# A change to a kernel

A Trainium2 kernel in Tile for eight cores. Each change is traced through the code before it is run; then its result is given, and at the end why.

## The inputs

From the reference program:

~~~python
D_MODEL = 2048
BATCH = 1
SEQ = 512
DEPTH = 1
HEAD_DIM = 64
A_HEADS = 16
A_KV_HEADS = 2
WINDOW = 128
BLOCK = 128
B_HEADS = 16
KV_RANK = 256
IDX_HEADS = 16
IDX_DIM = 64
TOPK_MAX = 256
NUM_BUCKETS = 32
MAX_DISTANCE = 128
D_FF = 5632
CONV_WIDTH = 3
EPS = 1e-6
NEG_INF = -1e30
IDX_SCALE = IDX_DIM ** -0.5 * IDX_HEADS ** -0.5
MIX_WIDTH = (A_HEADS + B_HEADS) * HEAD_DIM
A_Q = A_HEADS * HEAD_DIM
A_KV = A_KV_HEADS * HEAD_DIM
B_Q = B_HEADS * HEAD_DIM
I_Q = IDX_HEADS * IDX_DIM
IN_WIDTH = A_Q + 2 * A_KV + B_Q + KV_RANK + I_Q + IDX_DIM + IDX_HEADS
SPLIT_POINTS = (
    A_Q,
    A_Q + A_KV,
    A_Q + 2 * A_KV,
    A_Q + 2 * A_KV + B_Q,
    A_Q + 2 * A_KV + B_Q + KV_RANK,
    A_Q + 2 * A_KV + B_Q + KV_RANK + I_Q,
    A_Q + 2 * A_KV + B_Q + KV_RANK + I_Q + IDX_DIM,
)
kernel_name = "hymba_swa_dsa_convffn_adaln"
_drawn_inputs = setup_float32
def setup_float32(seed: int = 0) -> dict:
    key = jax.random.key(0)
    ks = jax.random.split(key, 20)
    f32 = jnp.float32
    nrm = lambda k, shape, s: jax.random.normal(k, shape, f32) * s
    return {
        "x": nrm(ks[0], (BATCH, SEQ, D_MODEL), 1.0),
        "c": nrm(ks[1], (BATCH, D_MODEL), 1.0),
        "w_mod": nrm(ks[2], (DEPTH, D_MODEL, 6 * D_MODEL), D_MODEL ** -0.5),
        "b_mod": nrm(ks[3], (DEPTH, 6 * D_MODEL), 0.02),
        "norm_attn": 1.0 + nrm(ks[4], (DEPTH, D_MODEL), 0.02),
        "w_in": nrm(ks[5], (DEPTH, D_MODEL, IN_WIDTH), D_MODEL ** -0.5),
        "attn_sinks": nrm(ks[6], (DEPTH, A_HEADS), 0.5),
        "kv_norm": 1.0 + nrm(ks[7], (DEPTH, KV_RANK), 0.02),
        "w_uk": nrm(ks[8], (DEPTH, B_HEADS, KV_RANK, HEAD_DIM), KV_RANK ** -0.5),
        "w_uv": nrm(ks[9], (DEPTH, B_HEADS, KV_RANK, HEAD_DIM), KV_RANK ** -0.5),
        "rel_bias": nrm(ks[10], (NUM_BUCKETS, A_HEADS + B_HEADS), 0.3),
        "w_out": nrm(ks[11], (DEPTH, MIX_WIDTH, D_MODEL), MIX_WIDTH ** -0.5),
        "norm_ffn": 1.0 + nrm(ks[12], (DEPTH, D_MODEL), 0.02),
        "w_up": nrm(ks[13], (DEPTH, D_MODEL, 2 * D_FF), D_MODEL ** -0.5),
        "conv_w": nrm(ks[14], (DEPTH, CONV_WIDTH, D_FF), CONV_WIDTH ** -0.5),
        "conv_b": nrm(ks[15], (DEPTH, D_FF), 0.02),
        "w_down": nrm(ks[16], (DEPTH, D_FF, D_MODEL), D_FF ** -0.5),
        "norm_final": 1.0 + nrm(ks[17], (D_MODEL,), 0.02),
    }
def setup_float32(seed=0):
    import zlib
    import numpy as np
    out = dict(_drawn_inputs(seed))
    spreads = {}
    factors = {'norm_attn': 5.738,
     'attn_sinks': 38.955,
     'kv_norm': 8.0,
     'norm_ffn': 4.123,
     'conv_b': 6.907,
     'norm_final': 8.224}
    for name, (base, spread) in spreads.items():
        noise = np.random.default_rng([zlib.crc32(name.encode()), seed]).standard_normal(out[name].shape)
        drawn = base * np.exp(spread * noise) if base else spread * noise
        out[name] = __import__('jax').numpy.asarray(drawn.astype(out[name].dtype))
    for name, factor in factors.items():
        out[name] = (out[name] * factor).astype(out[name].dtype)
    return out
def setup_inputs():
    return {k: jnp.asarray(v).astype(jnp.bfloat16) for k, v in setup_float32(0).items()}
~~~

## The kernel

This version passes the check below. Parts that the changes do not touch are left out, as marked.

~~~python
import math
import numpy as np
import ml_dtypes
import concourse.bass as bass
from concourse import mybir
F32 = mybir.dt.float32
F32R = mybir.dt.float32r
BF = mybir.dt.bfloat16
OP = mybir.AluOpType
AF = mybir.ActivationFunctionType
AX = mybir.AxisListType
G8 = [list(range(8))]
# ... lines 13 to 22 left out
def kernel(tc, ins, outs):
    nc = tc.nc
    pe, act, dve, pool_e, sync = nc.tensor, nc.scalar, nc.vector, nc.gpsimd, nc.sync
# ... lines 26 to 60 left out
    P = Pc.__enter__()
# ... lines 62 to 79 left out
    def psA(name, shape=(128, 512), dt=F32):
        return PS.tile(list(shape), dt, name=name, tag="A", bufs=4)
    def psB(name, shape=(128, 512), dt=F32):
        return PS.tile(list(shape), dt, name=name, tag="B", bufs=2)
    def psX(name, shape=(128, 512), dt=F32):
        return PS.tile(list(shape), dt, name=name, tag="X", bufs=2)
# ... lines 86 to 93 left out
    onesf = P.tile([128, 128], F32, name="onesf")
    mod = P.tile([128, 12], F32, name="mod")
    wuk = P.tile([128, 2, 2, 64], BF, name="wuk")
    wuv = P.tile([128, 2, 2, 64], BF, name="wuv")
    nfin = P.tile([128, 256], BF, name="nfin")
    sinkb = P.tile([128, 2], BF, name="sinkb")
# ... lines 100 to 112 left out
    snk = P.tile([128, 2], F32, name="snk")
    wukr = P.tile([128, 2, 128], F32R, name="wukr")
    mid_c = tc.sbuf_pool(name="mid", bufs=1)
    M = mid_c.__enter__()
    kia = M.tile([128, 8, 2, 64], BF, name="kia")
    qr = M.tile([128, 2, 8, 64], BF, name="qr")
    cka = M.tile([128, 8, 2, 64], F32R, name="cka")
    mka = M.tile([128, 8, 256], BF, name="mka")
    va = M.tile([128, 4, 64], BF, name="va")
    oT = [M.tile([128, 512], BF, name="oT%d" % a_) for a_ in range(2)]
    rel_t = [M.tile([128, 2, 256], F32, name="relt%d" % i, tag="relt%d" % i, bufs=1) for i in range(2)]
    junk_a, junk_d = (t_[:].rearrange("p a b -> p (a b)").bitcast(BF)[:, 0:512] for t_ in rel_t[:2])
    early_c = tc.sbuf_pool(name="early", bufs=1)
    E = early_c.__enter__()
    xs = M.tile([128, 4, 2048], BF, name="xs", tag="oga", bufs=1)
    wqi = E.tile([128, 16, 128], BF, name="wqi")
    wkw = E.tile([128, 16, 80], BF, name="wkw")
    kwh = E.tile([128, 16, 80], BF, name="kwh")
    kwl = E.tile([128, 16, 80], BF, name="kwl")
    gj = E.tile([128, 128], F32, name="gj")
    xo = E.tile([128, 16, 2, 64], BF, name="xo")
    wms = [E.tile([128, 16, 256], BF, name="wm%d" % s_) for s_ in range(2)]
    qx = E.tile([128, 16, 256], BF, name="qx")
    qih, qil = qx[:, :, 0:128], qx[:, :, 128:256]
    xT = E.tile([128, 16, 512], BF, name="xT")
    xTr = E.tile([128, 16, 512], F32R, name="xTr")
    xor_ = E.tile([128, 16, 64], F32R, name="xor_")
    wka = E.tile([128, 16, 64], BF, name="wka")
    wva = E.tile([128, 16, 64], BF, name="wva")
    wvs = E.tile([128, 16, 64], BF, name="wvs")
    vaf = E.tile([128, 2, 64], F32, name="vaf")
    vaf2 = E.tile([128, 4, 64], F32, name="vaf2")
    cmask = E.tile([128, 256], BF, name="cmask")
    onehs = E.tile([34, 640], BF, name="onehs")
    gs = E.tile([4, 640], BF, name="gs")
    qs = E.tile([128, 2, 8, 64], BF, name="qs")
    kf = E.tile([128, 64], F32, name="kf")
    S = E.tile([128, 256], F32, name="S")
    cand = E.tile([128, 128], F32, name="cand")
    wk = E.tile([128, 256], F32, name="wk")
    mx = wk[:, 0:128]
    ckf = E.tile([128, 2, 64], F32, name="ckf")
    cks = vaf[:]
    ssqp = P.tile([128, 4, 4], F32, name="ssqp")
    x_v = x_d.rearrange("(n p) d -> p n d", p=128)
    kvh = pid // 4
    def seg_load(dst, s_):
        sync.dma_start(out=dst, in_=wmod_v[:, :, bass.ds(pid * 256 + s_ * 2048, 256)])
    def gate(dst, src):
        pool_e.tensor_copy(out=dst, in_=src)
    def matvec(wt_, s_, ps_=psX):
        mp = ps_("mp", (128, 2, 2))
        for q in range(2):
            for k in range(16):
                pe.matmul(mp[:, q, :], lhsT=wt_[:, k, q * 128:(q + 1) * 128], rhs=csl[:, k, :], start=(k == 0), stop=(k == 15))
        tmp = P.tile([128, 2], F32, name="mvt%d" % s_)
        for q in range(2):
            i = s_ * 2 + q
            act.activation(out=tmp[:, q:q + 1], in_=mp[:, q, 0:1], func=AF.Identity, bias=vec1[:, i:i + 1])
            act.activation(out=mod[:, i:i + 1], in_=mp[:, q, 1:2], func=AF.Identity, bias=tmp[:, q:q + 1])
    def biascol(raw, lo_, n_, name, dup=False, scale=1.0):
        mp = psX("bp", (128, 2))
        for d in range(2 if dup else 1):
            for k in range(16):
                pe.matmul(mp[d * 64:d * 64 + n_, :], lhsT=raw[:, k, lo_:lo_ + n_], rhs=shl[:, k, :], start=(k == 0), stop=(k == 15))
        t0 = P.tile([128, 1], F32, name=name + "0")
        t = P.tile([128, 1], F32, name=name)
        act.activation(out=t0[:], in_=mp[:, 0:1], func=AF.Copy, scale=scale)
        act.activation(out=t[:], in_=mp[:, 1:2], func=AF.Identity, scale=scale, bias=t0[:])
# ... lines 182 to 196 stand in the diff
        for n in range(ntile):
            dve.tensor_scalar(out=dg[0:w, n, :], in0=identf[0:w, 0:w], scalar1=col[0:w, n:n + 1], scalar2=None, op0=OP.mult)
        for n in range(ntile):
            pe.matmul(bp_[:, n * w:(n + 1) * w], lhsT=onesf[0:w, :], rhs=dg[0:w, n, :], start=True, stop=True)
        t = E.tile([128, ntile * w], F32, name=name, tag="rbt%d" % ntile, bufs=1)
        act.copy(out=t[:], in_=bp_[:])
        return t
    def wftile(name, dt=F32R):
        return E.tile([128, 16, 128], dt, name=name, tag="wf", bufs=3)
# ... lines 206 to 214 left out
    seg_load(wms[1][:], 1)
    seg_load(wms[0][:], 0)
    dve.memset(stg[:], 0.0)
    dve.memset(onesf[:], 1.0)
    dve.tensor_copy(out=onesr[:], in_=onesf[:])
    cp = psB("cp", (128, 16), BF)
# ... lines 221 to 226 left out
    warm = psA("warm")
    def warmup(n_):
        for _ in range(n_):
            pe.matmul(warm[:, 0:256], lhsT=ident, rhs=cb[:], start=True, stop=True)
    vp1 = psB("vp1", (128, 32), BF)
    vec1 = P.tile([128, 32], F32, name="vec1")
    mp1 = psX("mp", (128, 2, 2))
    mp0 = psX("mp", (128, 2, 2))
    for mp_, w_ in ((mp1, wms[1]), (mp0, wms[0])):
# ... lines 236 to 240 left out
    for s_, mp_ in ((1, mp1), (0, mp0)):
        tmp = P.tile([128, 2], F32, name="mvt%d" % s_)
        dve.tensor_tensor(out=tmp[:], in0=mp_[:, :, 0], in1=vec1[:, s_ * 2:2 + s_ * 2], op=OP.add)
        dve.tensor_tensor(out=mod[:, s_ * 2:s_ * 2 + 2], in0=tmp[:], in1=mp_[:, :, 1], op=OP.add)
# ... lines 245 to 252 left out
    gate(wkw[0:1, 0, 0:1], m1s[0:1, 0:1])
    x_load(0)
    sync.dma_start(out=wkw[:], in_=win_v[:, :, 3584:3664])
# ... lines 256 to 261 left out
    for rt in range(2):
# ... lines 263 to 265 left out
    av = P.tile([128, 16], F32, name="av")
    shl = P.tile([128, 16, 2], BF, name="shl")
    avb = av[:].unsqueeze(2)
# ... lines 269 to 274 left out
    for ks in halves:
        dve.tensor_tensor(out=qif[:, ks, :], in0=wqi[:, ks, :], in1=avb[:, ks].to_broadcast([128, 8, 128]), op=OP.mult)
        act.copy(out=qih[:, ks, :], in_=qif[:, ks, :])
    for ks in halves:
# ... lines 279 to 281 left out
    def xT_block(q):
        for h_ in range(2):
# ... lines 284 to 288 left out
            ks = slice(q * 4 + h_ * 2, q * 4 + h_ * 2 + 2)
# ... lines 290 to 293 left out
        ks = slice(q * 4, q * 4 + 4)
# ... lines 295 to 309 left out
    for ks in halves:
        pool_e.tensor_tensor(out=kwf[:, ks, 0:80], in0=wkw[:, ks, :], in1=avb[:, ks].to_broadcast([128, 8, 80]), op=OP.mult)
# ... lines 312 to 316 left out
    for ks in halves:
        act.copy(out=kwh[:, ks, :], in_=kwf[:, ks, 0:80])
        pool_e.tensor_tensor(out=kwl[:, ks, :], in0=kwf[:, ks, 0:80], in1=kwh[:, ks, :], op=OP.subtract)
# ... lines 320 to 329 left out
    gr = psB("gr", (128, 128))
# ... lines 331 to 334 left out
    pool_e.tensor_tensor(out=wvs[:], in0=wva[:], in1=avb.to_broadcast([128, 16, 64]), op=OP.mult)
    wq3 = M.tile([128, 8192], BF, name="wq3", tag="oga", bufs=1)
    wckv = wq3[:, 0:4096].rearrange("p (k c) -> p k c", c=256)
    wqa = wq3[:, 4096:6144].rearrange("p (k c) -> p k c", c=128)
# ... lines 339 to 343 left out
    sync.dma_start(out=wckv, in_=win_v[:, :, 2304:2560])
    sync.dma_start(out=wqb, in_=win_v[:, :, bass.ds(pid * 128 + 1280, 128)])
    dve.tensor_copy(out=xTr[:, 0:4, :], in_=xT[:, 0:4, :])
    dve.scalar_tensor_tensor(out=gj[:], in0=gr[:], scalar=1.0, in1=identf, op0=OP.mult, op1=OP.mult, accum_out=stdo[:])
    st5 = P.tile([128, 5], F32, name="st5")
    rs5 = P.tile([128, 5], F32, name="rs5")
    dve.tensor_reduce(out=st5[:, 0:4], in_=ssqp[:], axis=AX.X, op=OP.add)
    dve.tensor_copy(out=st5[:, 4:5], in_=stdo[:])
    dve.tensor_scalar(out=st5[:], in0=st5[:], scalar1=1.0 / 2048, scalar2=1e-6, op0=OP.mult, op1=OP.add)
# ... lines 353 to 356 left out
    wkaf = wftile("wkaf")
    for k in range(16):
        act.activation(out=wkaf[:, k, :].rearrange("p (d c) -> p d c", d=2), in_=wka[:, k, :].unsqueeze(1).to_broadcast([128, 2, 64]), func=AF.Copy, scale=av[:, k:k + 1])
    stdB = rowbc(std, "stdB", 4, 128)
    rBo = rowbc(rsto, "rBo", 1, 64)
    dve.tensor_copy(out=xTr[:, 4:8, :], in_=xT[:, 4:8, :])
    for k_ in (2, 3):
        pool_e.tensor_copy(out=xTr[:, k_ * 4:k_ * 4 + 4, :], in_=xT[:, k_ * 4:k_ * 4 + 4, :])
    pool_e.tensor_copy(out=xor_[:], in_=xo[:, :, 0, :])
    qf = E.tile([128, 512], F32, name="qf", tag="pj", bufs=1)
    dve.scalar_tensor_tensor(out=qf[:], in0=stdB[:], scalar=bqi[:], in1=qip[:], op0=OP.mult, op1=OP.add)
    qsv = qs[:].rearrange("p x s (n i) -> p x n s i", n=4)
    qfv = qf[:].rearrange("p (n s i) -> p n s i", n=4, s=8)
    act.copy(out=qsv[:, 0], in_=qfv)
    gp, gp2 = psX("gp", (4, 512)), psX("gp2", (4, 128))
    pe.matmul(gp[:], lhsT=rel[:], rhs=onehs[:, 0:512], start=True, stop=True)
    pe.matmul(gp2[:], lhsT=rel[:], rhs=onehs[:, 512:640], start=True, stop=True)
    act.copy(out=gs[:, 0:512], in_=gp[:])
    act.copy(out=gs[:, 512:640], in_=gp2[:])
    kip = psB("kip", (128, 64))
# ... lines 377 to 381 left out
    dve.tensor_scalar(out=kf[:], in0=kf[:], scalar1=bki[:], scalar2=None, op0=OP.add)
    dve.tensor_copy(out=kis[:, 0, :], in_=kf[:])
    dve.tensor_tensor(out=kis[:, 1, :], in0=kf[:], in1=kis[:, 0, :], op=OP.subtract)
    dve.tensor_tensor(out=qsv[:, 1], in0=qfv, in1=qsv[:, 0], op=OP.subtract)
    with tc.collective(replica_groups=G8, shared_outs=[qr[:], kia[:]], sems=2) as cc:
        inc2 = cc.remote_dma_broadcast_einops(kia[:], kis[:], remote_sem=cc.sems[1], repeat="R p b t -> S p R b t")
# ... lines 388 to 402 stand in the diff
    sync.dma_start(out=xown[:], in_=x_v[:, :, bass.ds(pid * 256, 256)])
    sync.dma_start(out=nfin[:], in_=ins["norm_final"][bass.ds(pid * 256, 256)].unsqueeze(0).to_broadcast([128, 256]))
    for w in range(3):
        sync.dma_start(out=stg[w * 6:w * 6 + 5, :], in_=ins["conv_w"][0][w, bass.ds(pid * 704, 640)].rearrange("(j p) -> j p", p=128))
# ... lines 407 to 415 stand in the diff
        pool_e.tensor_tensor(out=wcf[rt][:], in0=wckv[:, :, rt * 128:(rt + 1) * 128], in1=avb.to_broadcast([128, 16, 128]), op=OP.mult)
    mone = P.tile([128, 2], F32, name="mone")
    mhalf = P.tile([128, 1], F32, name="mhalf")
# ... lines 419 to 424 stand in the diff
    rstB = stdB
    dve.reciprocal(out=rstB[:], in_=stdB[:])
    def proj(wf, ps_, ks=range(16), pp=None):
        pp = ps_("pp") if pp is None else pp
        for k in ks:
            pe.matmul(pp[:], lhsT=wf[:, k, :], rhs=xTr[:, k, :], start=(k == 0), stop=(k == 15))
        return pp
    kcv = kia[:].rearrange("p r b (n i) -> p b n r i", n=4)
    rel_t += [E.tile([128, 2, 256], F32, name="relx%d" % i, tag=("pj", "pk")[i], bufs=1) for i in range(2)]
    cnt = 0
    kap = None
    for rp in range(4):
        sps = [psA("sp%d" % j, (128, 2, 256)) for j in range(2)]
        for r2 in range(2):
            R = rp * 2 + r2
            for ti, (qx_, kx) in enumerate(((0, 0), (1, 0), (0, 1))):
                for g in range(2):
# ... lines 442 to 447 stand in the diff
            rt_ = rel_t[(rp % 2) * 2 + j]
            act.activation(out=rt_[:], in_=sps[j][:], func=AF.Relu)
            for r2 in range(2):
                h = (rp * 2 + r2) * 2 + j
# ... lines 452 to 454 left out
                else:
                    dve.scalar_tensor_tensor(out=a_[:], in0=rt_[:, r2, :], scalar=wt[:, h:h + 1], in1=(a_[:] if cnt else cmask[:]), op0=OP.mult, op1=OP.add)
                cnt += 1
    dve.tensor_tensor(out=S[:], in0=S[:], in1=wk[:], op=OP.add)
    for r in range(16):
        cur = S if r == 0 else wk
# ... lines 461 to 467 stand in the diff
            pe.matmul(ckp[:, rt, :], lhsT=xor_[:, k, :], rhs=wcf[rt][:, k, :], start=(k == 0), stop=(k == 15))
# ... lines 469 to 476 stand in the diff
    pool_e.tensor_tensor(out=css[:], in0=css[:], in1=mhalf[0:64, :], op=OP.pow)
    act.activation(out=ckn[:], in_=ckn[:], func=AF.Copy, scale=css[:])
    def proj_out(pp, b_, name, scale):
        t1 = E.tile([128, 512], F32, name=name + "1", tag="pj", bufs=1)
        t2 = E.tile([128, 512], F32, name=name + "2", tag="pk", bufs=1)
        act.copy(out=t1[:], in_=pp[:])
        pool_e.tensor_tensor(out=t2[:], in0=t1[:], in1=rstB[:], op=OP.mult)
        o = M.tile([128, 512], F32R, name=name, tag=name, bufs=1)
        act.activation(out=o[:], in_=t2[:], func=AF.Identity, bias=b_[:], scale=scale)
# ... lines 486 to 492 stand in the diff
    for rt in range(2):
        act.activation(out=kcs[:, rt, :], in_=ckt[:, rt, :], func=AF.Copy, scale=vec1[:, 30 + rt:31 + rt])
# ... lines 495 to 516 stand in the diff
    dve.tensor_reduce(out=thr[:], in_=mx, axis=AX.X, op=OP.min)
    dve.tensor_scalar(out=msk[:], in0=S[:], scalar1=thr[:], scalar2=NEG, op0=OP.is_lt, op1=OP.mult)
# ... lines 519 to 524 stand in the diff
        for n in (2 * i, 2 * i + 1):
            kb0, nk = max(n - 1, 0), (256 if n else 128)
            for j in range(2):
                o = sps[j][:, n % 2, 0:nk]
                pe.matmul(o, lhsT=qaT[j * 64:(j + 1) * 64, n * 128:(n + 1) * 128], rhs=kaT[j * 64:(j + 1) * 64, kb0 * 128:kb0 * 128 + nk], start=True, stop=False)
                pe.matmul(o, lhsT=rident, rhs=bst[:, j, 512 - nk:512], start=False, stop=True)
# ... lines 531 to 554 stand in the diff
        tpp = psX("tpA", (128, 2, 2, 128), BF)
        for j in range(2):
            for b in range(nb):
                pe.transpose(tpp[:, j, b, :], pr[:, j, b * 128:(b + 1) * 128], ident)
        pt = M.tile([128, 2, 2, 128], BF, name="ptA", tag="ptA", bufs=2)
        act.copy(out=pt[:, :, 0:nb, :], in_=tpp[:, :, 0:nb, :])
# ... lines 561 to 586 stand in the diff
    act.copy(out=vec[:], in_=vp[:])
    oga = M.tile([128, 2, 8, 512], BF, name="oga", tag="oga", bufs=1)
    early_c.__exit__(None, None, None)
    late_c = tc.sbuf_pool(name="late", bufs=1, reuse_waits="tile")
    L = late_c.__enter__()
    wua = [L.tile([128, 8, 768], BF, name="wua0")]
    actl = L.tile([128, 2, 8, 512], BF, name="actl")
    wub = [L.tile([128, 8, 640], BF, name="wub0")]
    wo = L.tile([128, 16, 256], BF, name="wo")
    wua.append(L.tile([128, 8, 768], BF, name="wua1"))
    wub.append(L.tile([128, 8, 640], BF, name="wub1"))
    wd = L.tile([128, 6, 8, 256], BF, name="wd")
    h2t = L.tile([128, 8256], BF, name="h2t")
# ... lines 600 to 602 left out
    def wus(m_, R, t_):
        return wua[m_][:, R, t_ * 128:(t_ + 1) * 128] if t_ < 6 else wub[m_][:, R, (t_ - 6) * 128:(t_ - 5) * 128]
    def wua_load(m_):
        sync.dma_start(out=wua[m_][:, :, 0:704], in_=wup_v[:, m_, :, bass.ds(pid * 704, 704)])
        sync.dma_start(out=wua[m_][:, :, 704:768], in_=wup_v[:, m_, :, bass.ds(pid * 704 + 5632 + 640, 64)])
# ... lines 608 to 613 stand in the diff
    sh2a = P.tile([128, 8, 2], F32, name="sh2a")
    m2s = P.tile([128, 2], F32, name="m2s")
    a2 = P.tile([128, 2], F32, name="a2")
    pool_e.tensor_scalar(out=a2[:], in0=mod[:, 8:10], scalar1=1.0, scalar2=None, op0=OP.add)
    pool_e.tensor_tensor(out=a2[:], in0=a2[:], in1=vec1[:, 28:30], op=OP.mult)
    pool_e.tensor_copy(out=m2s[:], in_=mod[:, 6:8])
# ... lines 620 to 622 left out
    oap = psB("oap")
    obp = psB("obp")
    sb = {}
    def b_logits(n):
        nk = (n + 1) * 128
        sb[n] = sps = [psA("sB") for j in range(2)]
        for j in range(2):
            o = sps[j][:, 0:nk]
            pe.matmul(o, lhsT=qbT[j * 64:(j + 1) * 64, n * 128:(n + 1) * 128], rhs=kBT[j * 64:(j + 1) * 64, 0:nk], start=True, stop=False)
        for j in range(2):
            pe.matmul(sps[j][:, 0:nk], lhsT=rident, rhs=bst[:, 2 + j, 512 - nk:512], start=False, stop=(n == 0))
        for j in range(2):
# ... lines 635 to 658 stand in the diff
            pt = L.tile([128, 4, 128], BF, name="ptB", tag="ptB", bufs=3)
            if j == 0:
                act.copy(out=pt[:, 0:n + 1, :], in_=tpp[:, 0:n + 1, :])
            else:
                dve.tensor_copy(out=pt[:, 0:n + 1, :], in_=tpp[:, 0:n + 1, :])
            sb["pt", n].append(pt)
    def b_pv(n):
# ... lines 666 to 696 stand in the diff
    act.copy(out=oT[1][:], in_=obp[:])
    with tc.collective(replica_groups=G8, shared_outs=[oga[:, 1]], sems=1, stream="o2") as cc:
        inc = cc.remote_dma_broadcast_einops(oga[:, 1], oT[1][:], remote_sem=cc.sems[0], repeat="R p f -> S p R f")
        cc.wait_inc(cc.sems[0], inc, acquire=[oga[:, 1]])
    shl2 = P.tile([128, 2, 8, 2], BF, name="shl2")
    s2v = sh2a[:].rearrange("p r m -> p m r")
    pool_e.tensor_copy(out=shl2[:, :, :, 0], in_=s2v)
    pool_e.tensor_tensor(out=shl2[:, :, :, 1], in0=s2v, in1=shl2[:, :, :, 0], op=OP.subtract)
    xoT = L.tile([128, 2, 512], BF, name="xoT")
    xtp = psA("xtp", (128, 2, 512), BF)
    for m_ in range(2):
        for n in range(4):
            pe.transpose(xtp[:, m_, n * 128:(n + 1) * 128], xown[:, n, m_ * 128:(m_ + 1) * 128], ident)
    act.copy(out=xoT[:], in_=xtp[:])
    mix = [psX("mix%d" % m_) for m_ in range(2)]
# ... lines 712 to 719 stand in the diff
        for t_ in range(11):
            for k in range(8):
                pe.matmul(bup[:, t_, :], lhsT=wus(m_, k, t_), rhs=shl2[:, m_, k, :], start=(k == 0), stop=(k == 7))
        t = P.tile([128, 11], F32, name="bu%d" % m_)
        act.copy(out=t[:], in_=bup[:, :, 0])
        dve.tensor_tensor(out=t[:], in0=t[:], in1=bup[:, :, 1], op=OP.add)
        return t
    x1 = L.tile([128, 2, 512], F32, name="x1")
    y1 = L.tile([128, 2, 512], BF, name="y1", tag="cnat", bufs=1)
    sq = L.tile([128, 2, 512], F32R, name="sq", tag="sq", bufs=1)
    for m_ in range(2):
        for R in range(8):
            pe.matmul(mix[m_][:], lhsT=wo[:, 8 + R, m_ * 128:(m_ + 1) * 128], rhs=oga[:, 1, R, :], start=False, stop=(R == 7))
        dve.scalar_tensor_tensor(out=x1[:, m_, :], in0=mix[m_][:], scalar=mod[:, 4 + m_:5 + m_], in1=xoT[:, m_, :], op0=OP.mult, op1=OP.add)
        act.activation(out=y1[:, m_, :], in_=x1[:, m_, :], func=AF.Copy, scale=a2[:, m_:m_ + 1])
# ... lines 735 to 737 left out
        act.activation(out=sq[:, m_, :], in_=x1[:, m_, :], func=AF.Square)
    sqr = psB("sqr", (1, 512))
# ... lines 740 to 742 left out
    act.copy(out=sqw[:], in_=sqr[:])
    sqp = psB("sqp", (128, 4))
    for n in range(4):
        pe.matmul(sqp[:, n:n + 1], lhsT=sqw[0:1, n * 128:(n + 1) * 128], rhs=onesf[0:1, 0:1], start=True, stop=True)
# ... lines 747 to 752 left out
    gate(wub[1][0:1, 0, 0:1], h2a[0:1, 1, 0, 0:1])
    wub_load(1)
# ... lines 755 to 757 left out
    actm = M.tile([128, 2, 8, 512], BF, name="actm", tag="oga", bufs=1)
    seg5 = actm[:, 1].rearrange("p r t -> p (r t)").rearrange("p (k c) -> p k c", c=256)
    seg_load(seg5, 5)
    slots = [actl[:, 0], actl[:, 1], actm[:, 0], actm[:, 1]]
# ... lines 762 to 766 left out
    def up_half(t_, m_):
        if m_ == 0:
            ups[t_] = psA("up")
# ... lines 770 to 775 left out
    dve.tensor_reduce(out=rs2t[:], in_=ssa[:].rearrange("p r n -> p n r"), axis=AX.X, op=OP.add)
    dve.tensor_scalar(out=rs2t[:], in0=rs2t[:], scalar1=1.0 / 2048, scalar2=1e-6, op0=OP.mult, op1=OP.add)
# ... lines 778 to 784 left out
    act.copy(out=rs2[:], in_=rs2p[:])
    x1t = L.tile([128, 4, 256], F32, name="x1t")
    for n2 in range(2):
# ... lines 788 to 792 left out
        act.copy(out=x1t[:, n2 * 2:n2 * 2 + 2, :], in_=xp1[:])
# ... lines 794 to 797 left out
    def biasup(lo_, hi_):
        bups = [psB("bup%d" % m_, (128, 11, 2)) for m_ in range(2)]
        for t_ in range(lo_, hi_):
# ... lines 801 to 803 left out
        sl = slice(lo_, hi_)
        act.copy(out=bu[:, sl], in_=bups[0][:, sl, 0])
        act.copy(out=but[:, sl], in_=bups[1][:, sl, 0])
        dve.tensor_tensor(out=bu[:, sl], in0=bu[:, sl], in1=bups[0][:, sl, 1], op=OP.add)
        dve.tensor_tensor(out=but[:, sl], in0=but[:, sl], in1=bups[1][:, sl, 1], op=OP.add)
        dve.tensor_tensor(out=bu[:, sl], in0=bu[:, sl], in1=but[:, sl], op=OP.add)
# ... lines 810 to 812 left out
    pool_e.tensor_tensor(out=ee[:, :, 1], in0=bu[:, 0:6], in1=vec[:, 0:6], op=OP.mult)
    pool_e.tensor_tensor(out=c2[:], in0=bu[:, 0:6], in1=vec[:, 6:12], op=OP.mult)
    pool_e.tensor_tensor(out=ee[:, :, 0], in0=ee[:, :, 1], in1=c2[:], op=OP.add)
    pool_e.tensor_tensor(out=c2[:], in0=bu[:, 0:6], in1=vec[:, 12:18], op=OP.mult)
    pool_e.tensor_tensor(out=c2[:], in0=c2[:], in1=ee[:, :, 0], op=OP.add)
    pool_e.tensor_tensor(out=c2[:], in0=c2[:], in1=vec[:, 18:24], op=OP.add)
    yp = []
    g2b = L.tile([128, 256], F32, name="g2b")
    for ji, j in enumerate(UPJ):
# ... lines 822 to 828 left out
        if ji == 2:
            matvec(seg5, 5)
            g2d = L.tile([128, 2, 128], F32, name="g2d")
            g2p = psX("g2p", (128, 256))
            for m_ in range(2):
                pool_e.tensor_scalar(out=g2d[:, m_, :], in0=identf, scalar1=mod[:, 10 + m_:11 + m_], scalar2=None, op0=OP.mult)
        if ji == 3:
            for m_ in range(2):
                pe.matmul(g2p[:, m_ * 128:(m_ + 1) * 128], lhsT=onesf[:], rhs=g2d[:, m_, :], start=True, stop=True)
            act.copy(out=g2b[:], in_=g2p[:])
            yp += [(psB if n < 2 else psX)("yp%d" % n, (128, 256)) for n in range(4)]
        if ji >= 3:
            i = ji - 3
            for R in range(8):
                for n in range(4):
                    down(UPJ[i], R, n, i == 0 and R == 0, False)
        t1 = M.tile([128, 512], F32, name="t1", tag="relt%d" % (ji % 2), bufs=1)
        dve.tensor_tensor(out=t1[:], in0=ups[j][:], in1=rs2[:], op=OP.mult)
        cw = [vec[0:w_, i * 6 + j:i * 6 + j + 1] for i in range(3)]
        cv = M.tile([128, 512], F32, name="cv", tag=("qaT", "kaT")[ji % 2], bufs=1)
        act.activation(out=cv[0:w_, :], in_=t1[0:w_, :], func=AF.Identity, scale=cw[2], bias=c2[0:w_, j:j + 1])
        asd = M.tile([128, 512], BF, name="asd", tag="prA", bufs=2)
        if j < 5:
            t2 = M.tile([128, 512], F32, name="t2", tag="qbT", bufs=1)
            dve.tensor_tensor(out=t2[:], in0=ups[j + 6][:], in1=rs2[:], op=OP.mult)
        else:
            g64 = M.tile([64, 512], F32, name="g64", tag="qbT", bufs=1)
            act.activation(out=g64[:], in_=t1[64:128, :], func=AF.Identity, bias=bu[64:128, 5:6])
        dve.scalar_tensor_tensor(out=cv[0:w_, 1:512], in0=t1[0:w_, 0:511], scalar=cw[1], in1=cv[0:w_, 1:512], op0=OP.mult, op1=OP.add)
        dve.scalar_tensor_tensor(out=cv[0:w_, 2:512], in0=t1[0:w_, 0:510], scalar=cw[0], in1=cv[0:w_, 2:512], op0=OP.mult, op1=OP.add)
        dve.tensor_tensor(out=cv[0:w_, 0:2], in0=cv[0:w_, 0:2], in1=ee[0:w_, j, :], op=OP.subtract)
        act.activation(out=cv[0:w_, :], in_=cv[0:w_, :], func=AF.Silu)
        if j < 5:
            dve.scalar_tensor_tensor(out=asd[:], in0=t2[:], scalar=bu[:, 6 + j:7 + j], in1=cv[:], op0=OP.add, op1=OP.mult)
        else:
            dve.tensor_tensor(out=asd[0:64, :], in0=cv[0:64, :], in1=g64[:], op=OP.mult)
        dst = acta[j][0:w_]
        with tc.collective(replica_groups=G8, shared_outs=[dst], sems=1, stream="u%d" % (ji % 2)) as cc:
            inc = cc.remote_dma_broadcast_einops(dst, asd[0:w_, :], remote_sem=cc.sems[0], repeat="R p f -> S p R f")
            cc.wait_inc(cc.sems[0], inc, acquire=[dst])
    x2 = L.tile([128, 4, 256], F32, name="x2", tag="sq", bufs=1)
    fj = L.tile([128, 256], F32, name="fj")
    fo = L.tile([128, 4, 129], F32, name="fo")
    fa = h2t[:].bitcast(F32).rearrange("p (n r c) -> p n r c", n=4, r=8)
    frs = P.tile([128, 4], F32, name="frs")
    def finish(n):
        f = frs[:, n:n + 1]
        dve.tensor_reduce(out=f, in_=fa[:, n, :, 128:129].rearrange("p r o -> p o r"), axis=AX.X, op=OP.add)
        pool_e.tensor_scalar(out=f, in0=f, scalar1=1.0 / 2048, scalar2=1e-6, op0=OP.mult, op1=OP.add)
        pool_e.tensor_tensor(out=f, in0=f, in1=mhalf[:], op=OP.pow)
        fs = wo[:, (n % 2) * 8:(n % 2) * 8 + 8, :]
        dve.tensor_scalar(out=fs[:, 0:4], in0=fa[:, n, 0:4, 0:128].bitcast(BF), scalar1=f, scalar2=None, op0=OP.mult)
        act.activation(out=fs[:, 4:8], in_=fa[:, n, 4:8, 0:128].bitcast(BF), func=AF.Copy, scale=f)
# ... lines 882 to 890 left out
    for n in range(4):
        dve.tensor_tensor(out=x2[:, n, :], in0=yp[n][:], in1=g2b[:], op=OP.mult)
        dve.tensor_tensor(out=x2[:, n, :], in0=x2[:, n, :], in1=x1t[:, n, :], op=OP.add)
        act.activation(out=fj[:], in_=x2[:, n, :], func=AF.Square, accum_out=fo[:, n, 128:129])
# ... lines 895 to 906 left out
~~~

## The check

Each version is built for the chip and then run in the instruction-level simulator with its race detector on. The run must end, and the outputs must be finite and agree with the reference within bounds. A version can fail by a data race, a semaphore race, a deadlock, NaN or inf, wrong values, a read of memory that it has not written, or a refusal by the build. The simulator fills memory that was never written with NaN and refuses most reads of bytes that still belong to an earlier tile. Tile gives a tile its slot at its first write; tiles of one tag take their slots in the order in which the code first writes them, while other ready work may be reordered; a deadlock over slots is found when the kernel is built. The race detector takes semaphore waits and drains, with what follows from them, as order. Queue order serves between TensorE's matmuls and transposes, except in the row-tile case below; on another engine it does not order a compute instruction's write after an earlier compute instruction's read, whatever the distance. It also counts as data races, when nothing orders them, two engines on one PSUM bank and 32-partition quadrant, reads included; two matmuls from different row tiles of one tiling mode into one bank and quadrant; and two Pool instructions in which different Q7 cores both read or both write the same 16 partitions, the cores being counted from each operand's start partition. A wait on an engine's compute instruction covers its earlier compute instructions. Most reads of SBUF or PSUM bytes last written under another tensor's name are refused, padding included.

## Change 1, to the kernel above

~~~diff
--- before.py
+++ after.py
@@ -182,15 +182,18 @@
         return t
     def biasrow(raw, lo_, n_, name):
         mp = psX("br", (2, n_))
-        for k in range(16):
-            pe.matmul(mp[:], lhsT=shl[:, k, :], rhs=raw[:, k, lo_:lo_ + n_], start=(k == 0), stop=(k == 15))
-        t0 = P.tile([2, n_], F32, name=name + "0")
-        act.copy(out=t0[:], in_=mp[:])
-        mb = psX("brb", (128, n_))
-        pe.matmul(mb[:], lhsT=onesf[0:2, :], rhs=t0[:], start=True, stop=True)
-        t = P.tile([128, n_], F32, name=name)
-        act.copy(out=t[:], in_=mb[:])
-        return t
+        def part(ks):
+            for k in ks:
+                pe.matmul(mp[:], lhsT=shl[:, k, :], rhs=raw[:, k, lo_:lo_ + n_], start=(k == 0), stop=(k == 15))
+        def done():
+            t0 = P.tile([2, n_], F32, name=name + "0")
+            act.copy(out=t0[:], in_=mp[:])
+            mb = psX("brb", (128, n_))
+            pe.matmul(mb[:], lhsT=onesf[0:2, :], rhs=t0[:], start=True, stop=True)
+            t = P.tile([128, n_], F32, name=name)
+            act.copy(out=t[:], in_=mb[:])
+            return t
+        return part, done
     def rowbc(col, name, ntile, w):
         bp_ = psX("rb", (128, ntile * w))
         dg = E.tile([128, ntile, w], F32, name=name + "d", tag="rbd%d" % ntile, bufs=1)
@@ -388,15 +391,22 @@
         inc = cc.remote_dma_broadcast_einops(qr[:], qs[:], remote_sem=cc.sems[0], rearrange="R p x S t -> S p x R t")
         cc.wait_inc(cc.sems[1], inc2, acquire=[kia[:]])
         cc.wait_inc(cc.sems[0], inc, acquire=[qr[:]])
-    bwi = biasrow(wkw, 64, 16, "bwi")
+    part, done = biasrow(wkw, 64, 16, "bwi")
+    part(range(16))
+    bwi = done()
     wip = psB("wip", (128, 16))
     for k in range(16):
         for w_ in (kwh, kwl):
             pe.matmul(wip[:], lhsT=xo[:, k].rearrange("p d t -> p (d t)"), rhs=w_[:, k, 64:80], start=(k == 0 and w_ is kwh), stop=(k == 15 and w_ is kwl))
+    bck_part, bck_done = biasrow(wckv, 0, 256, "bck")
+    bck_part(range(8))
     dve.scalar_tensor_tensor(out=wt[:], in0=bwi[:], scalar=stdo, in1=wip[:], op0=OP.mult, op1=OP.add)
     gate(wq3[0:1, 4096:4097], qs[0:1, 1, 0, 0:1])
     sync.dma_start(out=wqa, in_=win_v[:, :, bass.ds(pid * 128, 128)])
     sync.dma_start(out=gscr[:, :], in_=gs[:])
+    seg_load(wms[0][:], 2)
+    seg_load(wms[1][:], 3)
+    seg_load(qx[:], 4)
     base = gscr[:, :]
     src = bass.AP(base.tensor, 0, [[1, 128], [640, 4], [1, 512]])
     sync.dma_start(out=bst[:], in_=src)
@@ -407,9 +417,6 @@
         sync.dma_start(out=stg[w * 6 + 5:w * 6 + 6, 0:64], in_=ins["conv_w"][0][w:w + 1, bass.ds(pid * 704 + 640, 64)])
     sync.dma_start(out=stg[18:23, :], in_=ins["conv_b"][0][bass.ds(pid * 704, 640)].rearrange("(j p) -> j p", p=128))
     sync.dma_start(out=stg[23:24, 0:64], in_=ins["conv_b"][0:1, bass.ds(pid * 704 + 640, 64)])
-    seg_load(wms[0][:], 2)
-    seg_load(wms[1][:], 3)
-    seg_load(qx[:], 4)
     wcf = []
     for rt in range(2):
         wcf.append(wftile("wcf%d" % rt))
@@ -419,6 +426,8 @@
     pool_e.memset(mone[:], -1.0)
     pool_e.memset(mhalf[:], -0.5)
     pool_e.tensor_copy(out=snk[:], in_=sinkb[:])
+    snkn = P.tile([128, 2], F32, name="snkn")
+    pool_e.tensor_scalar(out=snkn[:], in0=sinkb[:], scalar1=-1.0, scalar2=None, op0=OP.mult)
     pool_e.tensor_copy(out=wukr[:], in_=wuk[:].rearrange("p r h d -> p r (h d)"))
     wqbf = wftile("wqbf")
     pool_e.tensor_tensor(out=wqbf[:], in0=wqb, in1=avb.to_broadcast([128, 16, 128]), op=OP.mult)
@@ -442,6 +451,9 @@
                     for j in range(2):
                         pe.matmul(sps[j][g * 64:(g + 1) * 64, r2, :], lhsT=qr[j * 64:(j + 1) * 64, qx_, R, :],
                                   rhs=kcv[j * 64:(j + 1) * 64, kx, 2 * g:2 * g + 2], start=(ti == 0), stop=(ti == 2))
+        if rp == 0:
+            bck_part(range(8, 16))
+            bck = bck_done()
         if rp >= 1:
             kap = proj(wkaf, psB, range((rp - 1) * 5, rp * 5 + (rp == 3)), kap)
         for j in range(2):
@@ -461,7 +473,6 @@
         dve.max(out=cand[:, r * 8:(r + 1) * 8], in_=cur[:])
         if r < 15:
             dve.match_replace(out=wk[:], in_to_replace=cand[:, r * 8:(r + 1) * 8], in_values=cur[:], imm_value=-3e38)
-    bck = biasrow(wckv, 0, 256, "bck")
     ckp = psB("ckp", (64, 2, 128))
     for rt in range(2):
         for k in range(16):
@@ -469,8 +480,11 @@
     ckn = E.tile([64, 2, 128], F32, name="ckn")
     cks = E.tile([64, 2, 128], F32, name="cks")
     css = P.tile([64, 1], F32, name="css")
+    wqaf = wftile("wqaf")
+    for k in range(7):
+        act.activation(out=wqaf[:, k, :], in_=wqa[:, k, :], func=AF.Copy, scale=av[:, k:k + 1])
+    pool_e.tensor_tensor(out=wqaf[:, 7:16], in0=wqa[:, 7:16], in1=avb[:, 7:16].to_broadcast([128, 9, 128]), op=OP.mult)
     act.activation(out=ckn[:], in_=ckp[:], func=AF.Copy, scale=rsto[0:64, :])
-    wqaf = wftile("wqaf")
     pool_e.tensor_tensor(out=ckn[:], in0=ckn[:], in1=bck[0:64, :].rearrange("p (r c) -> p r c", r=2), op=OP.add)
     act.activation(out=cks[:], in_=ckn[:], func=AF.Square, accum_out=css[:])
     pool_e.tensor_scalar(out=css[:], in0=css[:], scalar1=1.0 / 256, scalar2=1e-6, op0=OP.mult, op1=OP.add)
@@ -486,7 +500,16 @@
         return o
     bka = biascol(wka, 0, 64, "bka", dup=True)
     bqb = biascol(wqb, 0, 128, "bqb", scale=0.125)
+    kaT = proj_out(kap, bka, "kaT", 1.0)
     qbp = proj(wqbf, psA)
+    bva_part, bva_done = biasrow(wva, 0, 64, "bva")
+    bva_part(range(16))
+    vap = psB("vap", (128, 4, 64))
+    def va_proj(n):
+        for k in range(16):
+            pe.matmul(vap[:, n, :], lhsT=xT[:, k, n * 128:(n + 1) * 128], rhs=wvs[:, k, :], start=(k == 0), stop=(k == 15))
+    va_proj(0)
+    va_proj(1)
     ckt = psX("ckt", (128, 2, 64))
     for rt in range(2):
         pe.transpose(ckt[:, rt, :], ckn[:, rt, :], identf[0:64, 0:64])
@@ -495,22 +518,23 @@
     with tc.collective(replica_groups=G8, shared_outs=[cka[:]], sems=1, stream="c") as cc:
         inc = cc.remote_dma_broadcast_einops(cka[:], kcs[:], remote_sem=cc.sems[0], repeat="R p b t -> S p R b t")
         cc.wait_inc(cc.sems[0], inc, acquire=[cka[:]])
-    pool_e.tensor_tensor(out=wqaf[:], in0=wqa, in1=avb.to_broadcast([128, 16, 128]), op=OP.mult)
-    kaT = proj_out(kap, bka, "kaT", 1.0)
-    bva = biasrow(wva, 0, 64, "bva")
-    vap = psB("vap", (128, 4, 64))
-    for n in range(4):
-        for k in range(16):
-            pe.matmul(vap[:, n, :], lhsT=xT[:, k, n * 128:(n + 1) * 128], rhs=wvs[:, k, :], start=(k == 0), stop=(k == 15))
     qbT = proj_out(qbp, bqb, "qbT", 0.125)
+    va_proj(2)
+    va_proj(3)
+    bva = bva_done()
     for s_, w_ in ((2, wms[0][:]), (3, wms[1][:]), (4, qx[:])):
         matvec(w_, s_)
+    bqa = biascol(wqa, 0, 128, "bqa", scale=0.125)
+    qap = proj(wqaf, psA)
     for n in range(4):
         act.activation(out=vaf2[:, n, :], in_=vap[:, n, :], func=AF.Copy, scale=rst[:, n:n + 1])
     pool_e.tensor_tensor(out=va[:], in0=vaf2[:], in1=bva[:].unsqueeze(1).to_broadcast([128, 4, 64]), op=OP.add)
-    bqa = biascol(wqa, 0, 128, "bqa", scale=0.125)
-    qap = proj(wqaf, psA)
-    qaT = proj_out(qap, bqa, "qaT", 0.125)
+    dmy = P.tile([128, 1], F32, name="dmy")
+    act.activation(out=dmy[:], in_=mone[:, 0:1], func=AF.Exp)
+    ccv = cka[:].rearrange("p r b (n i) -> p b n r i", n=4)
+    cnat = E.tile([128, 2, 512], BF, name="cnat", tag="pk", bufs=1)
+    for rt in range(2):
+        act.copy(out=cnat[:, rt, :].rearrange("p (n r i) -> p n r i", n=4, r=8), in_=ccv[:, rt])
     mg = psX("mg", (128, 128))
     pe.matmul(mg[:], lhsT=swapf, rhs=cand[:, ::-1], start=True, stop=True)
     dve.tensor_tensor(out=mx, in0=cand[:], in1=mg[:], op=OP.max)
@@ -519,6 +543,22 @@
     with tc.collective(replica_groups=G8, shared_outs=[mka[:]], sems=1, stream="m") as cc:
         inc = cc.remote_dma_broadcast_einops(mka[:], msk[:], remote_sem=cc.sems[0], repeat="R (q i) f -> S (R i) q f", sizes={"q": 8, "i": 16})
         cc.wait_inc(cc.sems[0], inc, acquire=[mka[:]])
+    qat2 = E.tile([128, 512], F32, name="qat2", tag="pj", bufs=1)
+    dve.tensor_tensor(out=qat2[:], in0=qap[:], in1=rstB[:], op=OP.mult)
+    qaT = M.tile([128, 512], F32R, name="qaT", tag="qaT", bufs=1)
+    act.activation(out=qaT[:], in_=qat2[:], func=AF.Identity, bias=bqa[:], scale=0.125)
+    kBT = M.tile([128, 512], F32R, name="kBT", tag="relt0", bufs=1)
+    kbp = psX("kbp")
+    for rt in range(2):
+        pe.matmul(kbp[:], lhsT=wukr[:, rt, :], rhs=ccv[:, rt], start=(rt == 0), stop=(rt == 1))
+    act.copy(out=kBT[:], in_=kbp[:])
+    vbp = psX("vbp")
+    for n in range(4):
+        for rt in range(2):
+            pe.matmul(vbp[:, n * 128:(n + 1) * 128], lhsT=cnat[:, rt, n * 128:(n + 1) * 128], rhs=wuv[:, rt].rearrange("p h d -> p (h d)"), start=(rt == 0), stop=(rt == 1))
+    vBt = M.tile([128, 2, 4, 128], BF, name="vBt", tag="relt1", bufs=1)
+    vB = vBt[:, 0]
+    act.copy(out=vB, in_=vbp[:].rearrange("p (n d) -> p n d", n=4))
     sw = {}
     def swa_logits(i):
         sw[i] = sps = [psA("sA%d" % j, (128, 2, 256)) for j in range(2)]
@@ -531,24 +571,35 @@
     nmA = P.tile([128, 4, 2], F32, name="nmA")
     denA = P.tile([128, 4, 2], F32, name="denA")
     esA = P.tile([128, 4, 2], F32, name="esA")
-    def swa_max(n):
-        nk = 256 if n else 128
-        for j in range(2):
-            dve.tensor_reduce(out=nmA[:, n, j:j + 1], in_=sw[n // 2][j][:, n % 2, 0:nk], axis=AX.X, op=OP.max)
-    def swa_exp(n):
-        nk = 256 if n else 128
-        for j in range(2):
-            pool_e.tensor_scalar(out=nmA[:, n, j:j + 1], in0=nmA[:, n, j:j + 1], scalar1=snk[:, j:j + 1], scalar2=-1.0, op0=OP.max, op1=OP.mult)
-        pr = M.tile([128, 2, 256], BF, name="prA", tag="prA", bufs=2)
-        for j in range(2):
-            act.activation(out=pr[:, j, 0:nk], in_=sw[n // 2][j][:, n % 2, 0:nk], func=AF.Exp, bias=nmA[:, n, j:j + 1], accum_out=denA[:, n, j:j + 1])
-        for j in range(2):
-            act.activation(out=esA[:, n, j:j + 1], in_=snk[:, j:j + 1], func=AF.Exp, bias=nmA[:, n, j:j + 1])
-        pool_e.tensor_tensor(out=denA[:, n], in0=denA[:, n], in1=esA[:, n], op=OP.add)
-        pool_e.tensor_tensor(out=denA[:, n], in0=denA[:, n], in1=mone[:], op=OP.pow)
-        for j in range(2):
-            pool_e.tensor_scalar(out=pr[:, j, 0:nk], in0=pr[:, j, 0:nk], scalar1=denA[:, n, j:j + 1], scalar2=None, op0=OP.mult)
-        sw["pr", n] = pr
+    def swa_max(i):
+        n0 = 2 * i
+        for j in range(2):
+            if i == 0:
+                for n in range(2):
+                    dve.tensor_reduce(out=nmA[:, n, j:j + 1], in_=sw[0][j][:, n, 0:(256 if n else 128)], axis=AX.X, op=OP.max, negate=True)
+            else:
+                dve.tensor_reduce(out=nmA[:, 2:4, j], in_=sw[1][j][:], axis=AX.X, op=OP.max, negate=True)
+        v = nmA[:, n0:n0 + 2]
+        dve.tensor_tensor(out=v, in0=v, in1=snkn[:].unsqueeze(1).to_broadcast([128, 2, 2]), op=OP.min)
+        dve.tensor_tensor(out=esA[:, n0:n0 + 2], in0=v, in1=snk[:].unsqueeze(1).to_broadcast([128, 2, 2]), op=OP.add)
+    def swa_exp(i):
+        n0 = 2 * i
+        for n in (n0, n0 + 1):
+            nk = 256 if n else 128
+            sw["pr", n] = pr = M.tile([128, 2, 256], BF, name="prA", tag="prA", bufs=2)
+            for j in range(2):
+                act.activation(out=pr[:, j, 0:nk], in_=sw[i][j][:, n % 2, 0:nk], func=AF.Exp, bias=nmA[:, n, j:j + 1], accum_out=denA[:, n, j:j + 1])
+        act.activation(out=esA[:, n0:n0 + 2], in_=esA[:, n0:n0 + 2], func=AF.Exp)
+    def swa_norm(i):
+        n0 = 2 * i
+        v = denA[:, n0:n0 + 2]
+        dve.tensor_tensor(out=v, in0=v, in1=esA[:, n0:n0 + 2], op=OP.add)
+        dve.reciprocal(out=v, in_=v)
+        for n in (n0, n0 + 1):
+            nk = 256 if n else 128
+            pr = sw["pr", n]
+            for j in range(2):
+                dve.tensor_scalar(out=pr[:, j, 0:nk], in0=pr[:, j, 0:nk], scalar1=denA[:, n, j:j + 1], scalar2=None, op0=OP.mult)
     def swa_pv(n):
         kb0, nb = max(n - 1, 0), (2 if n else 1)
         pr = sw["pr", n]
@@ -561,26 +612,6 @@
         for j in range(2):
             for b in range(nb):
                 pe.matmul(oap[j * 64:(j + 1) * 64, n * 128:(n + 1) * 128], lhsT=va[:, kb0 + b, :], rhs=pt[:, j, b, :], start=(b == 0), stop=(b == nb - 1))
-    swa_logits(0)
-    swa_logits(1)
-    for n in range(4):
-        swa_max(n)
-    ccv = cka[:].rearrange("p r b (n i) -> p b n r i", n=4)
-    kBT = M.tile([128, 512], F32R, name="kBT", tag="relt0", bufs=1)
-    kbp = psX("kbp")
-    for rt in range(2):
-        pe.matmul(kbp[:], lhsT=wukr[:, rt, :], rhs=ccv[:, rt], start=(rt == 0), stop=(rt == 1))
-    act.copy(out=kBT[:], in_=kbp[:])
-    vbp = psX("vbp")
-    cnat = E.tile([128, 2, 512], BF, name="cnat", tag="pj", bufs=1)
-    for rt in range(2):
-        act.copy(out=cnat[:, rt, :].rearrange("p (n r i) -> p n r i", n=4, r=8), in_=ccv[:, rt])
-    for n in range(4):
-        for rt in range(2):
-            pe.matmul(vbp[:, n * 128:(n + 1) * 128], lhsT=cnat[:, rt, n * 128:(n + 1) * 128], rhs=wuv[:, rt].rearrange("p h d -> p (h d)"), start=(rt == 0), stop=(rt == 1))
-    vBt = M.tile([128, 2, 4, 128], BF, name="vBt", tag="relt1", bufs=1)
-    vB = vBt[:, 0]
-    act.copy(out=vB, in_=vbp[:].rearrange("p (n d) -> p n d", n=4))
     vp = psX("vp", (128, 24), BF)
     pe.transpose(vp[:], stg[:], ident[0:24, 0:24])
     vec = P.tile([128, 24], F32, name="vec")
@@ -608,6 +639,7 @@
     def wub_load(m_):
         sync.dma_start(out=wub[m_][:], in_=wup_v[:, m_, :, bass.ds(pid * 704 + 5632, 640)])
     wua_load(0)
+    wub_load(0)
     gate(wo[0:1, 0, 0:1], mka[0:1, 0, 0:1])
     sync.dma_start(out=wo[:], in_=ins["w_out"][0].rearrange("(k p) c -> p k c", p=128)[:, :, bass.ds(pid * 256, 256)])
     wua_load(1)
@@ -635,24 +667,29 @@
             for g in range((nk + 255) // 256 if n else 0):
                 wd_ = min(256, nk - g * 256)
                 pe.matmul(sps[j][:, g * 256:g * 256 + wd_], lhsT=ident, rhs=mka[:, g * 4 + n, 0:wd_], start=False, stop=(g * 256 + wd_ == nk))
-    def b_soft(n):
+    def b_max(n):
+        sb["nm", n] = []
+        for j in range(2):
+            nm = P.tile([128, 1], F32, name="nmB", tag="nmB", bufs=8)
+            dve.tensor_reduce(out=nm[:], in_=sb[n][j][:, 0:(n + 1) * 128], axis=AX.X, op=OP.max, negate=True)
+            sb["nm", n].append(nm)
+    def b_exp(n):
         nk = (n + 1) * 128
-        nms, dens, prs = [], [], []
-        for j in range(2):
-            nms.append(P.tile([128, 1], F32, name="nmB", tag="nmB", bufs=4))
-            dve.tensor_reduce(out=nms[j][:], in_=sb[n][j][:, 0:nk], axis=AX.X, op=OP.max, negate=True)
-        for j in range(2):
-            dens.append(P.tile([128, 1], F32, name="denB", tag="denB", bufs=4))
-            prs.append(L.tile([128, 512], BF, name="prB", tag="prB", bufs=4))
-            act.activation(out=prs[j][:, 0:nk], in_=sb[n][j][:, 0:nk], func=AF.Exp, bias=nms[j][:], accum_out=dens[j][:])
-        for j in range(2):
-            dve.reciprocal(out=dens[j][:], in_=dens[j][:])
-            dve.tensor_scalar(out=prs[j][:, 0:nk], in0=prs[j][:, 0:nk], scalar1=dens[j][:], scalar2=None, op0=OP.mult)
-        sb["pr", n] = prs
+        sb["pr", n] = []
+        for j in range(2):
+            den = P.tile([128, 1], F32, name="denB", tag="denB", bufs=8)
+            pr = L.tile([128, 512], BF, name="prB", tag="prB", bufs=4)
+            act.activation(out=pr[:, 0:nk], in_=sb[n][j][:, 0:nk], func=AF.Exp, bias=sb["nm", n][j][:], accum_out=den[:])
+            sb["pr", n].append((pr, den))
+    def b_norm(n):
+        nk = (n + 1) * 128
+        for pr, den in sb["pr", n]:
+            dve.reciprocal(out=den[:], in_=den[:])
+            dve.tensor_scalar(out=pr[:, 0:nk], in0=pr[:, 0:nk], scalar1=den[:], scalar2=None, op0=OP.mult)
     def b_tp(n):
         sb["pt", n] = []
         for j in range(2):
-            pr = sb["pr", n][j]
+            pr = sb["pr", n][j][0]
             tpp = psX("tpB", (128, 4, 128), BF)
             for b in range(n + 1):
                 pe.transpose(tpp[:, b, :], pr[:, b * 128:(b + 1) * 128], ident)
@@ -666,31 +703,43 @@
         for j in range(2):
             for b in range(n + 1):
                 pe.matmul(obp[j * 64:(j + 1) * 64, n * 128:(n + 1) * 128], lhsT=vB[:, b, j * 64:(j + 1) * 64], rhs=sb["pt", n][j][:, b, :], start=(b == 0), stop=(b == n))
+    b_logits(0)
+    swa_logits(0)
+    b_max(0)
+    swa_max(0)
+    b_exp(0)
     swa_exp(0)
+    swa_logits(1)
+    b_norm(0)
+    swa_max(1)
+    swa_norm(0)
+    b_logits(3)
+    b_max(3)
+    b_exp(3)
     swa_exp(1)
-    b_logits(0)
+    b_tp(0)
+    b_norm(3)
+    swa_norm(1)
     swa_pv(0)
-    swa_exp(2)
-    b_soft(0)
     swa_pv(1)
-    swa_exp(3)
-    b_logits(3)
+    b_logits(2)
+    b_pv(0)
+    b_tp(3)
+    b_max(2)
+    b_exp(2)
     swa_pv(2)
-    b_soft(3)
     swa_pv(3)
     act.copy(out=oT[0][:], in_=oap[:])
     with tc.collective(replica_groups=G8, shared_outs=[oga[:, 0]], sems=1, stream="o") as cc:
         inc = cc.remote_dma_broadcast_einops(oga[:, 0], oT[0][:], remote_sem=cc.sems[0], repeat="R p f -> S p R f")
         cc.wait_inc(cc.sems[0], inc, acquire=[oga[:, 0]])
-    b_tp(0)
-    b_logits(2)
-    b_pv(0)
-    b_soft(2)
-    b_tp(3)
     b_logits(1)
     b_pv(3)
-    b_soft(1)
+    b_norm(2)
+    b_max(1)
+    b_exp(1)
     b_tp(2)
+    b_norm(1)
     b_pv(2)
     b_tp(1)
     b_pv(1)
@@ -712,8 +761,6 @@
     for m_ in range(2):
         for R in range(8):
             pe.matmul(mix[m_][:], lhsT=wo[:, R, m_ * 128:(m_ + 1) * 128], rhs=oga[:, 0, R, :], start=(R == 0), stop=False)
-    gate(wub[0][0:1, 0, 0:1], oga[0:1, 1, 0, 0:1])
-    wub_load(0)
     UPJ = [5, 0, 1, 2, 3, 4]
     def biasup(m_):
         bup = psB("bup", (128, 11, 2))
~~~

### Trace

1. Hunks in order.
 - `biasrow` splits into `part`/`done` closures; PSUM tag X, P tiles.
 - After the `qr`/`kia` collective: `bck_part(range(8))` opens an X tile early, and the `seg_load`s of segments 2, 3, 4 move ahead of the `bst` load.
 - `snkn`, a P tile [128,2], is added on Pool.
 - In the rp loop at rp 0: `bck_part(range(8, 16))` and `bck_done()`.
 - `wqaf` (tag wf) is written by ACT for k 0..6 and by Pool for 7..15.
 - `kaT`, `bva` and `vap` move; `bva` is split around `ckt`.
 - `qap`, `dmy` and `cnat` (now tag pk) move or appear; `qat2` (tag pj), `kBT`, `vBt` come before the attention.
 - The softmax of A is regrouped per pair (`swa_max/exp/norm`, DVE for Pool).
 - `wub_load(0)` moves up and its gate goes.
 - `b_soft` splits in three, nmB/denB bufs 4 to 8; the attention issue order is new.

2. `biasrow` values. For bwi, `part(range(16))` then `done()` gives the old sequence. For bck, k=0 has `start`, k=7 neither flag, k=8 resumes, k=15 has `stop`. Does something clear the bank's bits meanwhile? Between the halves the matmuls go to `sps`, tag A; no other X tile is first written. The Trainium skill's PSUM page limits a `first_mm` clear to its own bank, so the sum survives. `mp` is [2,256] fp32, 1 KiB, one bank. `bck_done` needs a second X slot; bwi's `brb` was released by its `act.copy`. The closures keep their own `mp` and `name`.

3. Source of bck: `wckv` is loaded by `sync.dma_start(out=wckv, ...)` before the collective, under wq3's name. The later gate writes only column 4096, outside 0:4096. Closed.

4. `seg_load(qx[:], 4)` overwrites `qih`/`qil`. The `qip` result is already consumed by `qf` earlier in code, so its matmuls are earlier readers and Tile makes the DMA wait. The wms readers mp0 and mp1 are older still. The `gscr` store still precedes the `bst` load in code.

5. Tag wf, three slots: wkaf, wcf0, wcf1 are live, then wqbf, then wqaf. wqbf can take the slot of wkaf after rp 3, whose range is 10..15 (rp 1: 0..4, rp 2: 5..9, total 16). wqaf needs a wcf slot, freed by the `ckp` matmuls, which stand before it and need neither wqbf nor wqaf. No cycle. Coverage is 7 + 9 = 16 slices. `avb[:, 7:16]` is [128,9,1] broadcast to [128,9,128]; the ACT form matches that of `wkaf`. `wqa` is loaded before.

6. Tag X around bva: `br` (bva) takes one slot until `bva_done`, `ckt` the other. The next X tile is `brb`, written after `act.copy(out=t0[:], in_=mp[:])` released `br`. No third tile comes between. Tag B: kap is released by the `kaT` copy, ckp by the `ckn` activation, both before `vap` in code. `va_proj(2)` starts in vap's bank after groups 0 and 1 have ended; cleared bits leave their data, so the four column blocks stand. vap is read only after all four, then freed for oap/obp.

7. Tags pj/pk: relx0/relx1, then t1/t2 of kaT, t1/t2 of qbT, then cnat in pk and qat2 in pj. Each is 2048 bytes. cnat is [2,512] BF, 2048 bytes. Their predecessors' readers precede in code. rstB is live for qat2, and DVE takes one PSUM input, `qap`. kBT and vBt take relt0/relt1 after the rp loop's readers. `ccv` is defined before its uses; cka is acquired by then. `dmy` reads written `mone` and has no reader.

8. Softmax A. i=0: four reduces, n=0 over 128 columns, n=1 over 256. i=1: [128,2,256] into `nmA[:, 2:4, j]`, shape [128,2], with both n fully written. Then min(-max, -snk) = -max(max, snk), and esA = snk - m, exponentiated once. Broadcast of [128,1,2] over n keeps j innermost, as in nmA. snkn comes from sinkb on Pool, a full 128 partitions in SBUF. The denominator is den + es, inverted once per pair. Values agree with the old formula. Can ACT and DVE meet in one bank? Each exp of the pair follows the `tensor_tensor` on `v`, which follows all the reduces of that pair.

9. Tag A, four slots, new order: b0 (2), s0 (2), s1 (2), b3 (2), b2 (2), b1 (2). s1 needs b0, freed by `b_exp(0)`. b3 needs s0, freed by `swa_exp(0)`. b2 can take the slots of b3, freed by `b_exp(3)`. b1 can then take those of s1, freed by `swa_exp(1)`. Every freeing read stands earlier. A bank passing between row tiles 0 and 64 has those reads between, so the PE writes are ordered.

10. Tag prA has bufs=2. `swa_exp(0)` takes pr0 and pr1; `swa_exp(1)` first writes pr2 in `act.activation(out=pr[:, j, 0:nk] ...)`, yet pr0's last readers are the transposes of `swa_pv(0)`, later in code. Is it a deadlock? Those transposes need `swa_norm(0)`, which is earlier and needs only exp(0), and an X slot. X order is tpB(0) twice, then tpA(0), tpA(1). tpB(0) needs prB of n=0, which `b_norm(0)` normalises, and ptB has three slots for its two copies. The `pt` copies of `swa_pv` use tag ptA. None of these needs pr2, nor s1's PSUM slots.

11. That leaves only program order. Other ready work may be reordered, and same-tag order concerns only first writes: PE can run `b_tp(0)` and `swa_pv(0)`/`(1)`, and ACT the ptA copies, while pr2 waits. `b_logits(2)` stands after both pv calls. `b_exp(3)` does not use prA. `swa_norm(1)` waits for exp(1) and no transpose of pr0 or pr1 needs it. The dependency graph is acyclic: pr2 after tpA(0), pr3 after tpA(1), then norm(1), pv(2), pv(3).

12. Tag prB, four slots: n=0, n=3, then n=2 needs the pair of n=0, freed by `b_tp(0)`; n=1 needs that of n=3, freed by `b_tp(3)`. ptB, three slots: b_tp(3) follows b_pv(0); b_tp(2) follows b_pv(3); b_tp(1) follows b_pv(2). nmB and denB have eight slots for eight tiles. `b_tp` reads `sb["pr", n][j][0]`, matching the tuple. Each norm precedes its tp: 0, 3, 2, 1. b_pv covers all four n before `act.copy(out=oT[1][:] ...)`; swa_pv covers all four before oT[0].

13. `wub_load(0)`: the full [128,8,640] tile is DMA-written, so the gate initialised nothing. Its reuse waits concern early tiles, whose readers all precede the late pool in code and need no load queued after it. Ready signals of `oga` still belong to `tc.collective`; stream order c, m, o, o2 is unchanged.

14. Space: P gains eight [128,1] slots, snkn and dmy, a few hundred bytes. PSUM tags keep their counts; E and M gain no tag of new size. The P total cannot be formed.

15. Weighing: no race, uninitialised read or wrong index follows from the printed lines. The riskiest new access is the first write of pr2 in `swa_exp(1)` ahead of `swa_pv(0)`. It closes because `swa_norm(0)` and `b_tp(0)`, which gate pr0's transposes, depend on nothing after pr2. The residual risk is how the scheduler handles that inversion. A pass is expected.

Verdict before the run: it passes the check (chance of passing: 79 in 100).

### Result

The version deadlocked.

~~~text
concourse.bass_interp.DeadlockException: Deadlock detected!
Tile tpA_1567 (needed by I-1568, InstMatmult from kernel.py::609) is waiting for a slot of tag 'X' of pool 'ps' (bufs=2); all of that tag's slots are held by tpB_1549, tpB_1553.
Tile prA_1542 (needed by I-1543, InstActivation from kernel.py::591) is waiting for a slot of tag 'prA' (without tag= or offset=, a tile's tag is its name) of pool 'mid' (bufs=2); all of that tag's slots are held by prA_1491, prA_1494.
If the tiles on a line above must be live at the same time, raise bufs= for their tag or give some of them another tag.
Core 0, ins I-1544, InstActivation from kernel.py::591 deadlocked waiting for instruction I-1543, InstActivation from kernel.py::591 to start in instruction I-1544
Core 0, ins I-1546, InstActivation from kernel.py::591 deadlocked waiting for instruction I-1544, InstActivation from kernel.py::591 to start in instruction I-1546
Core 0, ins I-1548, InstActivation from kernel.py::592 deadlocked waiting for instruction I-1547, InstActivation from kernel.py::591 to start in instruction I-1548
Core 0, ins I-1552, InstTensorCopy from kernel.py::698 deadlocked waiting for instruction I-1548, InstActivation from kernel.py::592 to start in instruction I-1552
Core 0, ins I-1556, InstTensorCopy from kernel.py::700 deadlocked waiting for instruction I-1552, InstTensorCopy from kernel.py::698 to start in instruction I-1556
Core 0, ins I-1557, InstReciprocal from kernel.py::687 deadlocked waiting 
~~~

## Trying a fix

`prA_1542`, first written by I-1543 (line 591) in `swa_exp(1)`, needs a slot held by `prA_1491` or `prA_1494`, written in `swa_exp(0)`. Their last reads are the line 609 transposes of `swa_pv(0)` and `swa_pv(1)`. `tpA_1567` waits for tag X, held by `tpB_1549` and `tpB_1553` of `b_tp(0)`. Their copies, I-1552 (698) and I-1556 (700), stand behind the exponentials: 1552 waits for I-1548 (592), which waits for I-1547. That closes the cycle; step 11's reordering does not happen. The message is cut at line 687's wait. The change set it off by calling `swa_exp(1)` before `swa_pv(0)` with two slots. Both transposing calls can be put ahead of `swa_exp(1)`; more prA slots would also do, but need unprinted SBUF room.

~~~diff
--- before.py
+++ after.py
@@ -717,10 +717,10 @@
     b_max(3)
     b_exp(3)
-    swa_exp(1)
     b_tp(0)
     b_norm(3)
-    swa_norm(1)
     swa_pv(0)
     swa_pv(1)
+    swa_exp(1)
+    swa_norm(1)
     b_logits(2)
     b_pv(0)
~~~

With every engine in code order, `b_tp(0)` needs `b_norm(0)`, and its copies free X for `swa_pv(0)` and `swa_pv(1)`. Their transposes free both prA slots before `swa_exp(1)`. That call still precedes `b_logits(2)`. Later prB, ptB and X reuses also follow their freeing reads. No slot or byte is added. The remaining risk is a race or space fault elsewhere that the deadlock hid. Chance of passing: 83 in 100.

The patched version passed the check.

The run confirms that the printed deadlock is gone and that the check found no other fault; the patched version was not run on a chip. Without a slot more, the patch cures the fault for the check. It gives up issuing `swa_exp(1)` ahead of `b_tp(0)` and the first two `swa_pv` calls; `swa_logits(1)` and `swa_max(1)` stay early. Raising `bufs=` for `prA` at both allocations is another place, but needs SBUF room.

## Why change 1 failed

The deciding rule comes from the message: the freeing ScalarE copy did not pass the exponential that waited for a slot. That other ready work may be reordered is no promise that a slot cycle is resolved.

Before the change, `swa_pv(0)` preceded `swa_exp(2)` and `swa_pv(1)` preceded `swa_exp(3)`, so each third and fourth `pr` tile found a slot whose readers stood earlier.

On a chip. The build stops while the instructions are being ordered, so no program exists and nothing reaches a chip.

The trace in hindsight. Step 10 found the inversion and dismissed it with "None of these needs pr2". It counted the slots of `ptB` but did not ask which engine makes the copies: with `if j == 0:` the first is `act.copy`, written after all the exponentials of `swa_exp(1)`. The second is `dve.tensor_copy`, yet the message has it, I-1556, waiting for I-1552 to start, which agrees with the rule that tiles of one tag, here `ptB`, are first written in code order. So neither slot of tag X came free.

Step 11 then took a reordering for a certain one and called the graph acyclic. Writing out ScalarE's list in code order, with the first-write order of `ptB`, beside the two holders of tag X would have shown the cycle.

Step 15 named the riskiest access rightly, but closed it by dependence on `swa_norm(0)` and `b_tp(0)` alone. It left out that `b_tp(0)` holds X until its copies run. The patched version puts those copies, and the transposes that free `prA`, ahead of the second pair's exponentials.

To carry over. When work is regrouped so that more tiles of one tag are written before the first is read out, compare the live tiles with `bufs`. Where a write must wait for a slot and its engine keeps code order, follow every later instruction of that engine, in code order, and whatever waits for those on other engines, to see whether one of them frees a slot the releasing reader needs.
